# A change to a kernel

A Trainium2 kernel in Tile. Each change is traced through the code before it is run; then its result is given, and at the end why.

## The inputs

From the reference program:

~~~python
D_MODEL = 1024
BATCH = 1
SEQ = 1024
DEPTH = 1
DEC_BATCH = 8
DEC_SEQ = 1
PAST_LEN = 4096
PAGE_SIZE = 128
N_HEADS_A = 8
HEAD_DIM_A = 64
D_ATTN = N_HEADS_A * HEAD_DIM_A
DILATED_PATTERNS = ((128, 1), (512, 4), (2048, 16))
MAX_WINDOW = 2048
NUM_BUCKETS = 32
MAX_DISTANCE = 2048
N_HEADS_B = 16
HEAD_DIM_B = 64
D_INNER = N_HEADS_B * HEAD_DIM_B
N_SSM_GROUPS = 2
HEADS_PER_GROUP = N_HEADS_B // N_SSM_GROUPS
D_STATE = 128
CONV_WIDTH = 4
SSD_CHUNK = 128
D_XBC = D_INNER + 2 * N_SSM_GROUPS * D_STATE
D_MIX = D_ATTN + D_INNER
D_IN_PROJ = 3 * D_ATTN + D_INNER + D_XBC + N_HEADS_B
N_MEM = 256
N_HEADS_X = 4
HEAD_DIM_X = D_MODEL // N_HEADS_X
D_FF = ((8 * D_MODEL // 3 + 127) // 128) * 128
EPS = 1e-6
NEG_INF = -1e30
kernel_name = "hymba_dilated_ssd_macaron_step"
~~~

The reference program's inputs, by name, type and shape:

~~~text
x_prompt: float32 [1, 1024, 1024]
x_sample: float32 [8, 1, 1024]
cache_win_k: float32 [1, 8, 2048, 8, 64]
cache_win_v: float32 [1, 8, 2048, 8, 64]
cache_conv: float32 [1, 8, 3, 1536]
state_ssm: float32 [1, 8, 16, 64, 128]
cache_mem_k: float32 [1, 8, 256, 4, 256]
cache_mem_v: float32 [1, 8, 256, 4, 256]
mem_prompt: float32 [1, 256, 1024]
rel_bias: float32 [32, 8]
g_ffn1: float32 [1, 1024]
w1_gate: float32 [1, 1024, 2816]
w1_up: float32 [1, 1024, 2816]
w1_down: float32 [1, 2816, 1024]
g_mix: float32 [1, 1024]
w_in: float32 [1, 1024, 4112]
conv_w: float32 [1, 4, 1536]
conv_b: float32 [1, 1536]
dt_bias: float32 [1, 16]
a_log: float32 [1, 16]
d_skip: float32 [1, 16]
g_ssm: float32 [1, 1024]
w_out: float32 [1, 1536, 1024]
g_mem: float32 [1, 1024]
w_ck: float32 [1, 1024, 1024]
w_cv: float32 [1, 1024, 1024]
g_cross: float32 [1, 1024]
w_cq: float32 [1, 1024, 1024]
w_co: float32 [1, 1024, 1024]
g_ffn2: float32 [1, 1024]
w2_gate: float32 [1, 1024, 2816]
w2_up: float32 [1, 1024, 2816]
w2_down: float32 [1, 2816, 1024]
g_final: float32 [1024]
~~~

## The kernel

This version passes the check below. Parts that the changes do not touch are left out, as marked.

~~~python
import math
from contextlib import ExitStack, nullcontext
import numpy as np
import concourse.bass as bass
import concourse.tile as tile
from concourse import mybir
from concourse._compat import with_exitstack
F32 = mybir.dt.float32
F32R = mybir.dt.float32r
I32 = mybir.dt.int32
AF = mybir.ActivationFunctionType
OP = mybir.AluOpType
PSUM = bass.MemoryType.PSUM
DRAM = bass.MemoryType.DRAM
SEQ = 1024
NDEC = 8
T = SEQ + NDEC
DM = 1024
DFF = 2816
KD = DM // 128
EPS = 1e-6
NEG = -1e30
TGS = ((0, 344), (344, 344), (688, 344))
NTT = SEQ // 128
# ... lines 25 to 33 left out
def _shape_constants():
# ... lines 35 to 45 left out
    bd64 = ((r64 % 8)[:, None] == (np.arange(512) // 64)[None]).astype(np.float32)
    g64 = ((r64 // 8)[:, None] == np.arange(8)[None]).astype(np.float32)
    return {"hot": hot, "lnc": lncb, "bd64": bd64, "g64": g64}
@with_exitstack
def tile_step(ctx, tc, a, o, dbg=None):
# ... lines 51 to 54 left out
    dp = pool(name="scratch", bufs=1, space=DRAM)
    tp = pool(name="temps", bufs=2)
    rp = pool(name="rows", bufs=1)
    wp = pool(name="weights", bufs=3)
# ... lines 59 to 61 left out
    def A(name, dt=F32R):
        return ap.tile([128, T], dt, name=name, tag="A", bufs=16)
    def X(k, name="x", dt=F32):
        tag, bufs = (("x1", 4), ("x1", 4), ("x2", 2), ("x3", 2))[k // 2]
        return xp.tile([128, T], dt, name=name, tag=tag, bufs=bufs)
    def H(tag, name, dt=F32):
        return hp_.tile([128, 1040], dt, name=name, tag=tag, bufs=3)
    def tmp(name, tag=None, shape=(128, 344), dt=F32, bufs=None):
        return tp.tile(list(shape), dt, name=name, tag=tag or name, bufs=bufs)
    def sq_():
        return tmp("sq", bufs=4)
    def acc_():
        return tmp("acc", bufs=3)
    def tap(name, tiles, rows=128):
        if name in dbg:
            for i, t in enumerate(tiles):
                nc.sync.dma_start(dbg[name][i * rows:(i + 1) * rows], t)
    ip = cp.tile([128, 128], I32, name="ip")
    nc.gpsimd.iota(ip, pattern=[[1, 128]], base=0, channel_multiplier=-1)
    ident = cp.tile([128, 128], F32, name="ident")
    nc.vector.tensor_scalar(ident, ip, 0.0, None, op0=OP.is_equal)
# ... lines 83 to 86 left out
    one_g = cp.tile([128, 1], F32, name="one_g")
    nc.vector.memset(one_g, 1.0 / 512)
    st = {"weng": nc.vector}
    def boost():
        return tc.high_priority(offset=st["off"]) if st.get("off") else nullcontext()
    def phase(es, side="left", **pools):
        for key, bufs in pools.items():
            st["n"] = st.get("n", 0) + 1
            st[key] = es.enter_context(tc.tile_pool(name=f"{key}{st['n']}", bufs=bufs, side=side,
                                                    reuse_waits="tile"))
    pp = pool(name="psum", bufs=1, space=PSUM)
    def PD(name="pd"):
        return pp.tile([128, 512], F32, name=name, tag="d", bufs=3)
    def PT(name="pt"):
        return pp.tile([128, 4, 128], F32, name=name, tag="t", bufs=2)
    def PO(name="po"):
        return pp.tile([128, 512], F32, name=name, tag="o", bufs=1)
    flat = lambda p: p.rearrange("p a b -> p (a b)")
# ... lines 105 to 121 left out
    def gain(name, k):
        c = cols[name] + k
        return gv[:, c:c + 1]
    def rstd(out, ms):
        pn, n = out.shape
        v, y, w = (tmp(nm, shape=(128, 4), bufs=4)[:pn, :n] for nm in ("rs_v", "rs_y", "rs_w"))
        nc.vector.tensor_scalar(v, ms, EPS, None, op0=OP.add)
        nc.vector.tensor_scalar(w.bitcast(I32), v.bitcast(I32), 1, None, op0=OP.logical_shift_right)
        nc.vector.tensor_scalar(y.bitcast(I32), w.bitcast(I32), -1.0, float(0x5f3759df), op0=OP.mult, op1=OP.add)
        for i in range(3):
            nc.vector.scalar_tensor_tensor(w, y, -0.5, y, op0=OP.mult, op1=OP.mult)
            nc.vector.tensor_mul(w, w, v)
            nc.vector.scalar_tensor_tensor(out if i == 2 else y, w, 1.5, y, op0=OP.add, op1=OP.mult)
    QS = (0, 115, 229)
    def rstd_row(acc, one):
        p = PT("prow")
        pf = flat(p)
        for j, q in enumerate(QS):
            nc.tensor.matmul(pf[:115, 400 + j:401 + j], acc[:, q:q + 115], one, start=True, stop=True)
        c = tmp("rs_c", shape=(128, 4), bufs=4)
        rstd(c[:115, :3], pf[:115, 400:403])
        for j, q in enumerate(QS):
            nc.tensor.transpose(pf[:, q:q + 115], c[:115, j:j + 1].to_broadcast([115, 128]), ident[:115, :115])
        return pf[:, :344]
    def norm(g):
        return {"g": g, "xh": [A(f"xh{k}") for k in range(KD)], "xl": [A(f"xl{k}") for k in range(KD)],
                "acc": [acc_() for _ in TGS], "r": rp.tile([128, T], F32, name="r", tag="r")}
    def nstat(N, x, k, ti):
        t0, n = TGS[ti]
        s = slice(t0, t0 + n)
        acc = N["acc"][ti]
# ... lines 153 to 158 left out
    def nsplit(N, x, k, ti):
        t0, n = TGS[ti]
# ... lines 161 to 164 left out
    def wload(src, tags=("wh", "wl"), eng=None):
        with boost():
            own = tags[0] == "wh"
            raw = wp.tile([128, 1040], F32, name="wr", tag="wr", bufs=2)
            w = src.shape[1] * (src.shape[2] if len(src.shape) == 3 else 1)
            dst = raw[:, :w]
            if len(src.shape) == 3:
                dst = dst.rearrange("p (k c) -> p k c", c=src.shape[2])
            nc.sync.dma_start(dst, src)
            q = wp if own else st["dp"]
            hi = q.tile([128, 1024], F32R, name=tags[0], tag=tags[0], bufs=2 if own else 3)
            lo = q.tile([128, 1024], F32R, name=tags[1], tag=tags[1], bufs=2 if own else 3)
            nc.scalar.copy(hi[:, :w], raw[:, :w])
            e = eng or st["weng"]
            e.tensor_sub(lo[:, :w], raw[:, :w], hi[:, :w].bitcast(F32))
        return hi, lo
    def blk(W, k, n=128):
        return W[0][:, k * n:(k + 1) * n], W[1][:, k * n:(k + 1) * n]
    def dense(ps, prods):
        last, i = len(prods) * 3 - 1, 0
        for (wh, wl), (h, l) in prods:
            for w, v in ((wh, h), (wh, l), (wl, h)):
                nc.tensor.matmul(ps, w, v, start=i == 0, stop=i == last)
# ... lines 188 to 194 stand in the diff
            HH = {}
            for m in range(m0, m0 + c):
                G = first[0] if m == 0 else wload(cols_of(wg, m * 128))
                U = first[1] if m == 0 else wload(cols_of(wu, m * 128))
                hh, hl = H("ha", "hh", F32R)[:, :T], H("hb", "hl", F32R)[:, :T]
                HH[m] = (hh, hl)
                for t0, n in TGS:
                    s = slice(t0, t0 + n)
                    V = [(xh[k][:, s], xl[k][:, s]) for k in range(KD)]
                    pg = PD("pg")
                    dense(pg[:, :n], [(blk(G, k), V[k]) for k in range(KD)])
                    g1 = tmp("g1")
                    nc.vector.tensor_mul(g1, pg[:, :n], r[:, s])
                    nc.scalar.activation(g1, g1, AF.Silu)
                    pu = PD("pu")
                    dense(pu[:, :n], [(blk(U, k), V[k]) for k in range(KD)])
                    u1 = tmp("u1")
                    nc.vector.tensor_mul(u1, pu[:, :n], r[:, s])
# ... lines 213 to 218 stand in the diff
                s = slice(t0, t0 + n)
                for b in range(KD):
                    pd = PD("pd")
                    dense(pd[:, :n], [(blk(D[m], b), (HH[m][0][:, s], HH[m][1][:, s])) for m in range(m0, m0 + c)])
                    nc.vector.scalar_tensor_tensor(x[b][:, s], pd[:, :n], 0.5, x[b][:, s], op0=OP.mult, op1=OP.add)
                    if end:
                        fin(b, ti)
            m0 += c
# ... lines 227 to 232 stand in the diff
    r_scr = dp.tile([8, RP], F32, name="r_scr")
    u_scr = dp.tile([8, 128, RP], F32, name="u_scr")
    bd_scr = dp.tile([64, 385], F32, name="bd_scr")
    qd_scr = dp.tile([3, 8, 512], F32, name="qd_scr")
    sd_scr = dp.tile([8, 8], F32, name="sd_scr")
    dd_scr = dp.tile([32, 8], F32, name="dd_scr")
    bc_scr = dp.tile([2, 8, 256], F32, name="bc_scr")
    cq_scr = dp.tile([4, 8, 256], F32, name="cq_scr")
    mk_scr = dp.tile([DM, 256], F32, name="mk_scr")
    mv_scr = dp.tile([256, DM], F32, name="mv_scr")
    ph = ExitStack()
    phase(ph, dp=3)
    x = [X(k, f"x{k}") for k in range(KD)]
    N = norm("g_ffn1")
# ... lines 247 to 249 left out
    first = None
    for t3 in range(3):
        tiles = []
# ... lines 253 to 257 left out
        if t3 == 0:
            first = [wload(cols_of(a[w][0], 0)) for w in ("w1_gate", "w1_up")]
# ... lines 260 to 273 left out
        for t, n, xin in tiles:
            jk = st["dp"].tile([128, DM], F32, name="xjk", tag="dl")
# ... lines 276 to 281 left out
    hv = cp.tile([128, 2, 5, 6], F32, name="hv")
    gcv = gv[:, c0:c0 + 60].rearrange("p (i m) -> p i m", m=12)
    for g in range(2):
        for d, m, n in ((0, 4 * g, 4), (4, 8 + g, 1), (5, 10 + g, 1)):
            nc.vector.tensor_scalar(hv[:, g, :, d:d + n], gcv[:, :, m:m + n], 0.5, None, op0=OP.mult)
    rel = cp.tile([32, 8], F32, name="rel")
    nc.scalar.dma_start(rel, a["rel_bias"])
    for c in range(0, RP, 288):
        cs = slice(c, c + 288)
        hot, lnc, rb = acc_()[:32, :288], acc_()[:8, :288], sq_()[:8, :288]
        nc.scalar.dma_start(hot, a["hot"][:, cs])
        nc.scalar.dma_start(lnc, a["lnc"][:, cs])
# ... lines 294 to 296 left out
        nc.sync.dma_start(r_scr[:, cs], rb)
    for h in range(8):
        nc.sync.dma_start(u_scr[h], r_scr[h:h + 1].broadcast_to([128, RP]))
    rel8 = cp.tile([32, 8, 8], F32, name="rel8")
    nc.vector.tensor_copy(rel8, rel[:, None, :].to_broadcast([32, 8, 8]))
    for c, n in ((0, 192), (192, 193)):
        hot, rb = acc_()[:32, :n], sq_()[:64, :n]
        nc.scalar.dma_start(hot, a["hot"][:, RP + c:RP + c + n])
        p = PO("prb")
# ... lines 306 to 318 stand in the diff
    mx = ExitStack()
    phase(mx, mp=1)
    mp = st["mp"]
    st["weng"] = nc.gpsimd
    pre = ExitStack()
    def proj(N, W, evac, name="pj"):
        for t0, n in TGS:
            s = slice(t0, t0 + n)
            p = PD(name)
            dense(p[:, :n], [(blk(W, k), (N["xh"][k][:, s], N["xl"][k][:, s])) for k in range(KD)])
            with boost():
                evac(p[:, :n], s, n)
    r = M["r"]
    def qkv(hp):
        tag = "hb" if hp % 2 else "ha"
        q32, k32, v32 = (H(tag, nm)[:, :T] for nm in ("q32", "k32", "v32"))
        for i, (dst, sc) in enumerate(((q32, 0.125), (k32, 1.0), (v32, 1.0))):
            W = wload(cols_of(w_in, i * 512 + hp * 128))
            def ev(p, s, n, dst=dst, sc=sc):
                nc.vector.scalar_tensor_tensor(dst[:, s], p, sc, r[:, s], op0=OP.mult, op1=OP.mult)
            proj(M, W, ev, "pqkv")
        pd8 = PT("pd8")
        for i, v in enumerate((q32, k32, v32)):
            nc.tensor.transpose(pd8[:8, i], v[:, SEQ:T], ident)
        for i, n in ((0, 2), (2, 1)):
            c8 = acc_()[:8, :n * 128]
            nc.vector.tensor_copy(c8, flat(pd8)[:8, i * 128:(i + n) * 128])
# ... lines 346 to 361 stand in the diff
    wdt = pq.tile([128, KD, 16], F32, name="wdt")
    nc.sync.dma_start(wdt, cols_of(w_in, 4096, 16))
    wdr = pq.tile([128, KD, 32], F32R, name="wdr")
    nc.scalar.copy(wdr[:, :, 0:16], wdt)
    nc.vector.tensor_sub(wdr[:, :, 16:32], wdt, wdr[:, :, 0:16].bitcast(F32))
    dtb = pq.tile([128, 16], F32, name="dtb")
    nc.scalar.dma_start(dtb, a["dt_bias"].broadcast_to([128, 16]))
    alg = pq.tile([128, 16], F32, name="alg")
    nc.scalar.dma_start(alg, a["a_log"].broadcast_to([128, 16]))
    nal = mp.tile([128, 16], F32, name="nal")
    nc.scalar.activation(nal, alg, AF.Exp)
    nc.vector.tensor_scalar(nal, nal, -1.0, None, op0=OP.mult)
    dtk = mp.tile([128, 9, 16], F32, name="dtk")
    nc.vector.memset(dtk, 0.0)
    dfm = pq.tile([32, T], F32, name="dfm")
    for t0, n in TGS:
        s = slice(t0, t0 + n)
        p = PD("pdt")
        for i, v in enumerate(M["xh"] + M["xl"]):
            nc.tensor.matmul(p[:32, :n], wdr[:, i % KD, :], v[:, s], start=i == 0, stop=i == 2 * KD - 1)
# ... lines 382 to 396 left out
    nc.scalar.activation(e_, e_, AF.Exp, scale=-1.0)
# ... lines 398 to 433 left out
    at = ExitStack()
    phase(at, tq=1)
    tq = st["tq"]
    SL = lambda name, bufs, dt=F32: tq.tile([128, 1024], dt, name=name, tag=name, bufs=bufs)
    def attention(hp, q32, k32, v32):
# ... lines 439 to 454 left out
        for e in range(2):
# ... lines 456 to 469 left out
            for b in range(NTT):
# ... lines 471 to 479 left out
                nm = tmp("nm", shape=(128, 1), bufs=4)
# ... lines 481 to 485 left out
                th, tl = SL("th", 1, F32R), SL("tl", 1, F32R)
                for c in range(0, b + 1, 4):
# ... lines 488 to 492 left out
                    pf = flat(p)[:, :n * 128]
                    nc.scalar.copy(th[:, ss], pf)
                    nc.vector.tensor_sub(tl[:, ss], pf, th[:, ss].bitcast(F32))
# ... lines 496 to 498 left out
                for j in range(b + 1):
                    vc = slice(j * 128 + e * 64, j * 128 + e * 64 + 64)
                    kc = slice(j * 128, j * 128 + 128)
                    for i, (vv, tt) in enumerate(((vh, th), (vh, tl), (vl, th))):
                        nc.tensor.matmul(oc, vv[:, vc], tt[:, kc], start=j == 0 and i == 0, stop=j == b and i == 2)
                if b % 2:
                    og = acc_()[:64, :256]
                    nc.scalar.copy(og, po[:64, (b % 4 - 1) * 128:(b % 4 + 1) * 128])
                    nc.sync.dma_start(o_scr[h * 64:(h + 1) * 64, (b - 1) * 128:(b + 1) * 128], og)
    starts = []
    for hp in range(4):
        attention(hp, *heads[hp])
        starts.append(st["ps"])
        st["off"] = OFFA
        if hp < 3:
# ... lines 514 to 525 stand in the diff
    for i in range(2):
        nc.sync.dma_start(qk8[:8, i * 512:(i + 1) * 512], qd_scr[i])
    sd = tmp("sd", shape=(8, 8), bufs=1)
    nc.vector.tensor_mul(qk8[:8, :512], qk8[:8, :512], qk8[:8, 512:1024])
    nc.vector.tensor_reduce(sd, qk8[:8, :512].rearrange("b (h d) -> b h d", d=64), mybir.AxisListType.X, OP.add)
    nc.sync.dma_start(sd_scr, sd)
    def window(cache, b, j):
        dil = PATTERNS[j][1]
        return cache[0, b, 2048 - 128 * dil::dil].rearrange("p h d -> p (h d)")
    sc = mp.tile([128, 3, 64], F32, name="sc")
    hd = lambda t: t.rearrange("p (h d) -> p h d", d=64)
    for b in range(NDEC):
        ka, kb = H("hb", "ka"), H("hb", "kb")
        qb, k0, k12 = ka[:, :512], ka[:, 512:1024], kb[:, :1024]
        nc.sync.dma_start(qb, qd_scr[0, b:b + 1].broadcast_to([128, 512]))
        for j, dst in enumerate((k0, kb[:, :512], kb[:, 512:1024])):
# ... lines 542 to 545 left out
        nc.vector.tensor_reduce(sc[:, 0, b * 8:b * 8 + 8], hd(k0), mybir.AxisListType.X, OP.add)
# ... lines 547 to 559 left out
    nc.vector.tensor_scalar(nm64[:, 0:1], nm64[:, 0:1], -1.0, None, op0=OP.mult)
    nc.scalar.activation(S64, S64, AF.Exp, bias=nm64[:, 0:1], accum_out=nm64[:, 1:2])
    nc.vector.reciprocal(nm64[:, 1:2], nm64[:, 1:2])
    nc.vector.tensor_scalar(S64, S64, nm64[:, 1:2], None, op0=OP.mult)
    pz = [X(6, "pz"), X(7, "pz")]
    pzj = [t[:, i * 512:(i + 1) * 512].rearrange("p (b c) -> p b c", c=64) for t, i in ((pz[0], 0), (pz[0], 1), (pz[1], 0))]
    nc.vector.memset(pz[0][:, :1024], 0.0)
    nc.vector.memset(pz[1][:, :512], 0.0)
    p = PT("ppz")
    for j in range(3):
        nc.tensor.transpose(p[:, j, :64], S64[:, j * 128:(j + 1) * 128], ident[:64, :64])
    for j in range(3):
        diag = bass.AP(tensor=pzj[j].tensor, offset=pzj[j].offset, ap=[pzj[j].ap[0], [72, 8], [1, 8]])
        nc.vector.tensor_copy(diag, p[:, j, :64].rearrange("p (b h) -> p b h", h=8))
    g64 = cp.tile([64, 8], F32, name="g64")
    nc.scalar.dma_start(g64, a["g64"])
    gs = tmp("gs", shape=(64, 8), bufs=1)
    nc.vector.tensor_scalar(gs, g64, S64[:, 384:385], None, op0=OP.mult)
    p = PT("pgs")
    nc.tensor.transpose(p[:8, 0, :64], gs, ident[:64, :64])
    gsT = tmp("gsT", shape=(8, 64), bufs=1)
# ... lines 581 to 639 stand in the diff
                                                              ap=[[0, 64], [2, 8]]))
    hst = [None, None]
    b64 = lambda t, n=8: t[:, :, None].to_broadcast([128, n, 64])
    b128 = lambda t: t[:, None, :].to_broadcast([128, 8, 128])
    v8 = lambda t, n: t.rearrange("p (h n) -> p h n", n=n)
    def ssd(g, c):
        ck = slice(c * 128, (c + 1) * 128)
        B, C = xc[8 + g], xc[10 + g]
        hs = slice(g * 8, g * 8 + 8)
        bc = H("hb", "bc")[:, :1024]
        nc.sync.dma_start(bc, bass.AP(tensor=acs_scr.tensor, offset=acs_scr[c * 16 + g * 8].offset, ap=[[0, 128], [1, 1024]]))
        ac = acs[:, c, hs]
        E = sp.tile([128, 1024], F32, name="E", tag="E", bufs=2)
        for h in range(8):
            nc.scalar.activation(E[:, h * 128:(h + 1) * 128], bc[:, h * 128:(h + 1) * 128], AF.Relu, scale=-1.0,
                                 bias=ac[:, h:h + 1])
        nc.scalar.activation(E, E, AF.Exp, scale=-1.0)
        last = v8(bc, 128)[:, :, 127]
        dcy = tmp("dcy", shape=(128, 8), bufs=2)
# ... lines 659 to 686 left out
        py = PO("py")
        for j in range(4):
            for part in range(2 if c else 1):
                for e in range(2):
                    h = 2 * j + e
                    l = xd[j // 2][:, (h % 4) * 64:(h % 4 + 1) * 64] if part == 0 else hst[g][:, h * 64:(h + 1) * 64]
                    rr = E if part == 0 else bc
                    nc.tensor.matmul(py[e * 64:(e + 1) * 64, j * 128:(j + 1) * 128], l, rr[:, h * 128:(h + 1) * 128],
                                     start=part == 0, stop=part == 1 or not c, skip_group_check=True)
        for j in range(4):
            m = 4 * g + j
            nc.vector.scalar_tensor_tensor(xc[m][:, ck], xc[m][:, ck], dsk[:, m:m + 1], py[:, j * 128:(j + 1) * 128],
                                           op0=OP.mult, op1=OP.add)
        hn = sp.tile([128, 512], F32, name="hn", tag="hn", bufs=3)
# ... lines 701 to 703 left out
        else:
            nc.scalar.copy(hn, pst)
        hst[g] = hn
    def state_out(g):
        p = PT("phs")
        for j in range(4):
            nc.tensor.transpose(p[:, j], hst[g][:, j * 128:(j + 1) * 128], ident)
        sg = sp.tile([128, 1024], F32, name="hsg", tag="E", bufs=2)[:, :512].rearrange("p (j n) -> p j n", n=128)
        nc.scalar.copy(sg, p)
        st["late"] = nc.sync.dma_start(o[5][0, 0, g * 8:g * 8 + 8].rearrange("(j e) p n -> (e p) j n", e=2), sg).ins
# ... lines 714 to 735 stand in the diff
    cct = mp.tile([128, 6, NDEC, 3], F32, name="cct")
    ct = mp.tile([128, 6, NDEC], F32, name="ct")
    dtx = mp.tile([128, 4, NDEC], F32, name="dtx")
    yd = mp.tile([128, 4, NDEC], F32, name="yd")
    def dec_conv(g):
        cc_ = H("hb", "cch")[:24, :768]
        src = a["cache_conv"][0].rearrange("b i c -> (b i) c")
        for d, c, n in ((0, g * 512, 512), (512, 1024 + g * 128, 128), (640, 1280 + g * 128, 128)):
            nc.sync.dma_start(cc_[:, d:d + n], src[:, c:c + n])
        pf = flat(PT("pcc"))
        for m in range(6):
            nc.tensor.transpose(pf[:, m * 24:(m + 1) * 24], cc_[:, m * 128:(m + 1) * 128], ident[:24, :24])
        nc.vector.tensor_copy(cct.rearrange("p m b i -> p (m b i)"), pf[:, :144])
        wb = lambda i: hv[:, g, i, :, None].to_broadcast([128, 6, NDEC])
        xd = xcd[:, g]
        nc.vector.tensor_mul(xd, rawd[:, g], wb(4))
# ... lines 752 to 761 left out
        bcT = sq_()[:8, :256]
        nc.vector.tensor_copy(bcT, flat(p)[:8, :256])
        nc.sync.dma_start(bc_scr[g], bcT)
    def dec_ssm(g, b0):
        sv = H("hb", "sv")[:, :1024].rearrange("p (b j n) -> p b j n", b=2, n=128)
        hs = slice(g * 8, g * 8 + 8)
        for u in range(2):
            b = b0 + u
            nc.sync.dma_start(sv[:, u], a["state_ssm"][0, b, hs].rearrange("(j e) p n -> (e p) j n", e=2))
            bb = acc_()[:, :256]
            nc.sync.dma_start(bb, bc_scr[g, b:b + 1].broadcast_to([128, 256]))
            for j in range(4):
                t1 = tmp("t1", shape=(128, 128), bufs=2)
                nc.vector.tensor_scalar(t1, bb[:, :128], dtx[:, j, b:b + 1], None, op0=OP.mult)
                nc.vector.scalar_tensor_tensor(sv[:, u, j], sv[:, u, j], ddb[:, 1, g * 4 + j, b:b + 1], t1,
                                               op0=OP.mult, op1=OP.add)
                nc.vector.tensor_tensor_reduce(t1, sv[:, u, j], bb[:, 128:], 1.0, 0.0, OP.mult, OP.add, yd[:, j, b:b + 1])
            nc.sync.dma_start(o[11][0, b, hs].rearrange("(j e) p n -> (e p) j n", e=2), sv[:, u])
    def dec_out(g):
        nc.vector.tensor_mul(dtx, xcd[:, g, 0:4], dsk[:, g * 4:g * 4 + 4, None].to_broadcast([128, 4, NDEC]))
# ... lines 782 to 913 stand in the diff
        for m in range(KD):
            nsplit(N, x, m, ti)
    tap("x2", x)
    sp_.close()
    mx.close()
    w_cq, w_co = a["w_cq"][0], a["w_co"][0]
    r = N["r"]
    cc = ExitStack()
    phase(cc, cq=1)
    cq = st["cq"]
    acts = [None] * KD
    for h in range(4):
        qh = [H("ha", "qh", F32R)[:, :T] for _ in range(2)]
        ql = [H("hb", "ql", F32R)[:, :T] for _ in range(2)]
        cqd = cq.tile([8, 256], F32, name="cqd", tag="cqd", bufs=2)
        for d in range(2):
            W = wload(cols_of(w_cq, h * 256 + d * 128))
            def ev(p, s, n, d=d):
                q = tmp("g1")
                nc.vector.scalar_tensor_tensor(q, p, 1.0 / 16, r[:, s], op0=OP.mult, op1=OP.mult)
# ... lines 934 to 969 left out
        for mt in range(2):
# ... lines 971 to 976 left out
        nc.scalar.activation(S8, pf, AF.Exp, bias=nm8[:, 0:1], accum_out=nm8[:, 1:2])
# ... lines 978 to 982 left out
        for mt in range(2):
            nc.tensor.transpose(p[:, mt, :8], S8[:, mt * 128:(mt + 1) * 128], ident[:8, :8])
        for mt in range(2):
# ... lines 986 to 988 left out
        for b0 in (0, 4):
            for mt in range(2):
                vt = cached(a["cache_mem_v"], b0, mt)
# ... lines 992 to 1003 left out
        else:
            for d in range(2):
                h_, l_ = (t[:, SEQ:T] for t in acts[6 + d])
                nc.scalar.copy(h_, p[:, d, :8])
                nc.vector.tensor_sub(l_, p[:, d, :8], h_.bitcast(F32))
        for hf in range(2):
            pr = X(4, "cpr")[:, :1024].rearrange("p (j m) -> p j m", m=256)
            for tt in range(2):
# ... lines 1012 to 1019 left out
                nm = tmp("cnm", shape=(128, 2), bufs=4)
# ... lines 1021 to 1028 left out
            th = X(0, "cth", F32R)[:, :1024].rearrange("p (m t) -> p m t", t=512)
# ... lines 1030 to 1036 left out
            for d in range(2):
# ... lines 1038 to 1044 left out
                cs = slice(hf * 512, (hf + 1) * 512)
# ... lines 1046 to 1050 left out
                else:
                    h_, l_ = (t[:, cs] for t in acts[6 + d])
# ... lines 1053 to 1055 left out
    first = wload(cols_of(w_co, 0))
# ... lines 1057 to 1059 left out
    for k in range(6):
        ot = wp.tile([128, 1040], F32, name="cot", tag="wr", bufs=2)[:, :T]
        nc.sync.dma_start(ot, co_scr[k * 128:(k + 1) * 128])
        acts[k] = h_, l_ = A("coh"), A("col")
        nc.scalar.copy(h_, ot)
        nc.vector.tensor_sub(l_, ot, h_.bitcast(F32))
    N = norm("g_ffn2")
    for m in range(KD):
        W = first if m == 0 else wload(cols_of(w_co, m * 128))
        for ti, (t0, n) in enumerate(TGS):
# ... lines 1070 to 1076 left out
    first = [wload(cols_of(a[w][0], 0)) for w in ("w2_gate", "w2_up")]
    for ti in range(3):
# ... lines 1079 to 1081 left out
    phase(ph, dp=3)
# ... lines 1083 to 1085 left out
    def fin2(b, ti):
        t0, n = TG3[ti]
        s = slice(t0, t0 + n)
        if b == 0:
            sqs[ti] = ap.tile([128, T], F32, name="fsq", tag="A", bufs=16)
        acc = sqs[ti][:, :n]
# ... lines 1092 to 1136 left out
def kernel(**inputs):
# ... lines 1138 to 1148 left out
    for i, (shape, dtype) in enumerate(_OUTS):
        outs.append(nc.dram_tensor(f"out_{i}_dram", shape, mybir.dt.from_np(np.dtype(dtype)), kind="ExternalOutput").ap())
# ... lines 1151 to 1154 left out
~~~

## The check

Each version is built for the chip and then run in the instruction-level simulator with its race detector on. The run must end, and the outputs must be finite and agree with the reference within bounds. A version can fail by a data race, a semaphore race, a deadlock, NaN or inf, wrong values, a read of memory that it has not written, or a refusal by the build. The simulator fills memory that was never written with NaN and refuses most reads of bytes that still belong to an earlier tile. Tile gives a tile its slot at its first write; tiles of one tag take their slots in the order in which the code first writes them, while other ready work may be reordered; a deadlock over slots is found when the kernel is built.

## Change 1, to the kernel above

~~~diff
--- before.py
+++ after.py
@@ -188,7 +188,7 @@
                 i += 1
     def cols_of(w, c, n=128):
         return w.rearrange("(k p) n -> p k n", p=128)[:, :, c:c + n]
-    def ffn(x, N, wg, wu, wd, first, fin, chunks=(3, 3, 3, 3, 3, 3, 2, 2), last_tgs=TGS):
+    def ffn(x, N, wg, wu, wd, first, fin, chunks=(3, 3, 3, 3, 3, 3, 2, 2), last_tgs=TGS, mid=None):
         m0 = 0
         xh, xl, r = N["xh"], N["xl"], N["r"]
         for c in chunks:
@@ -213,6 +213,8 @@
                     nc.vector.tensor_mul(u1, u1, g1)
                     nc.scalar.copy(hh[:, s], u1)
                     nc.vector.tensor_sub(hl[:, s], u1, hh[:, s].bitcast(F32))
+                if mid:
+                    mid(m)
             D = {m: wload(wd[m * 128:(m + 1) * 128], ("dh", "dl")) for m in range(m0, m0 + c)}
             end = m0 + c == DFF // 128
             for ti, (t0, n) in enumerate(last_tgs if end else TGS):
@@ -227,6 +229,7 @@
     x_scr = dp.tile([DM, T], F32, name="x_scr")
     x2_scr = dp.tile([DM, T], F32, name="x2_scr")
     z_scr = dp.tile([DM, T], F32, name="z_scr")
+    xbc_scr = dp.tile([1536, SEQ], F32, name="xbc_scr")
     o_scr = dp.tile([512, T], F32, name="o_scr")
     co_scr = dp.tile([768, T], F32, name="co_scr")
     acs_scr = dp.tile([128, 128], F32, name="acs_scr")
@@ -306,13 +309,74 @@
         nc.tensor.matmul(p[:64, :n], rel8.rearrange("p b h -> p (b h)"), hot, start=True, stop=True)
         nc.scalar.copy(rb, p[:64, :n])
         nc.sync.dma_start(bd_scr[:, c:c + n], rb)
+    mT = [st["dp"].tile([128, 1024], F32R, name="mT", tag=tag).rearrange("p (k m) -> p k m", m=256)
+          for tag in ("dh", "dh", "dl", "dl")]
+    mTh, mTl = (lambda k: mT[k // 4][:, k % 4]), (lambda k: mT[2 + k // 4][:, k % 4])
+    for t in range(2):
+        mt = H("hb" if t else "ha", "mt")[:, :DM]
+        nc.sync.dma_start(mt, a["mem_prompt"][0, t * 128:(t + 1) * 128])
+        ms, rm = tmp("ms", shape=(128, 1), bufs=2), tmp("rm", shape=(128, 1), bufs=2)
+        jk = st["dp"].tile([128, DM], F32, name="mjk", tag="dl")
+        nc.scalar.activation(jk, mt, AF.Square, scale=1.0 / 32, accum_out=ms)
+        rstd(rm, ms)
+        nc.vector.tensor_scalar(mt, mt, rm, None, op0=OP.mult)
+        for hf in range(2):
+            p = PT("pmt")
+            for j in range(4):
+                k = hf * 4 + j
+                nc.tensor.transpose(p[:, j], mt[:, k * 128:(k + 1) * 128], ident)
+            for j in range(4):
+                k = hf * 4 + j
+                d = slice(t * 128, (t + 1) * 128)
+                nc.scalar.activation(mTh(k)[:, d], p[:, j], AF.Copy, scale=gain("g_mem", k))
+                nc.vector.scalar_tensor_tensor(mTl(k)[:, d], p[:, j], gain("g_mem", k), mTh(k)[:, d].bitcast(F32),
+                                               op0=OP.mult, op1=OP.subtract)
+    w_ck, w_cv = a["w_ck"][0], a["w_cv"][0]
+    def mem_k(m):
+        W = wload(cols_of(w_ck, m * 128))
+        p = PD("pmk")
+        dense(p[:, :256], [(blk(W, k), (mTh(k), mTl(k))) for k in range(KD)])
+        mk32 = sq_()[:, :256]
+        nc.scalar.copy(mk32, p[:, :256])
+        nc.sync.dma_start(mk_scr[m * 128:(m + 1) * 128], mk32)
+        p = PT("pmkt")
+        for t in range(2):
+            nc.tensor.transpose(p[:, t], mk32[:, t * 128:(t + 1) * 128], ident)
+        mkt = acc_()[:, :256]
+        nc.scalar.copy(mkt, flat(p)[:, :256])
+        nc.sync.dma_start(o[6][0, 0].rearrange("(t p) h d -> p t (h d)", p=128)[:, :, m * 128:(m + 1) * 128],
+                          mkt.rearrange("p (t d) -> p t d", d=128))
+    def mem_v(q4):
+        Ws = [wload(w_cv[i * 512:(i + 1) * 512].rearrange("(k p) n -> p k n", p=128)[:, :, q4 * 256:(q4 + 1) * 256])
+              for i in range(2)]
+        for t in range(2):
+            p = PD("pmv")
+            i = 0
+            for k in range(KD):
+                wh_, wl_ = blk(Ws[k // 4], k % 4, 256)
+                mh_, ml_ = mTh(k)[:, t * 128:(t + 1) * 128], mTl(k)[:, t * 128:(t + 1) * 128]
+                for l_, r_ in ((mh_, wh_), (mh_, wl_), (ml_, wh_)):
+                    nc.tensor.matmul(p[:, :256], l_, r_, start=i == 0, stop=i == 23)
+                    i += 1
+            mv32 = sq_()[:, :256]
+            nc.scalar.copy(mv32, p[:, :256])
+            rows, cs = slice(t * 128, (t + 1) * 128), slice(q4 * 256, (q4 + 1) * 256)
+            nc.sync.dma_start(o[7][0, 0].rearrange("m h d -> m (h d)")[rows, cs], mv32)
+            nc.sync.dma_start(mv_scr[rows, cs], mv32)
+    def mid1(m):
+        if m == 0:
+            for i in range(KD):
+                mem_k(i)
+        if m == 1:
+            for i in range(4):
+                mem_v(i)
     M = norm("g_mix")
     def fin1(b, ti):
         nsplit(M, x, b, ti)
         nstat(M, x, b, ti)
         if ti == 2:
             nc.sync.dma_start(x_scr[b * 128:(b + 1) * 128], x[b])
-    ffn(x, N, a["w1_gate"][0], a["w1_up"][0], a["w1_down"][0], first, fin1)
+    ffn(x, N, a["w1_gate"][0], a["w1_up"][0], a["w1_down"][0], first, fin1, mid=mid1)
     tap("x1", x)
     ph.close()
     w_in = a["w_in"][0]
@@ -346,16 +410,37 @@
             nc.sync.dma_start(qd_scr[i:i + n, :, hp * 128:(hp + 1) * 128].rearrange("i b c -> b i c"),
                               c8.rearrange("b (i c) -> b i c", c=128))
         return q32, k32, v32
-    def z_block(m):
-        W = wload(cols_of(w_in, 1536 + m * 128))
+    rawd = mp.tile([128, 2, 6, NDEC], F32, name="rawd")
+    def conv_block(m):
+        W = wload(cols_of(w_in, 2560 + m * 128))
+        gg, mi = (m // 4, m % 4) if m < 8 else (m % 2, 4 + (m >= 10))
+        hw = lambda i: hv[:, gg, i + 1, mi:mi + 1]
+        prev = [None]
         def ev(p, s, n):
-            zr = tmp("g1")
-            nc.vector.scalar_tensor_tensor(zr, p, 0.5, r[:, s], op0=OP.mult, op1=OP.mult)
-            th = tmp("u1")
-            nc.scalar.activation(th, zr, AF.Tanh)
-            nc.vector.scalar_tensor_tensor(th, th, 1.0, zr, op0=OP.add, op1=OP.mult)
-            nc.sync.dma_start(z_scr[m * 128:(m + 1) * 128, s], th)
-        proj(M, W, ev, "pzz")
+            raw = tq.tile([128, 347], F32, name="xr", tag="xr", bufs=2)
+            if s.start:
+                nc.vector.tensor_copy(raw[:, 0:3], prev[0][:, 344:347])
+            else:
+                nc.vector.memset(raw[:, 0:3], 0.0)
+            prev[0] = raw
+            nc.vector.tensor_mul(raw[:, 3:347], p, r[:, s])
+            c = min(n, SEQ - s.start)
+            cv, th = tmp("g1")[:, :c], tmp("u1")[:, :c]
+            nc.scalar.activation(cv, raw[:, 3:3 + c], AF.Identity, scale=hw(3), bias=hv[:, gg, 0, mi:mi + 1])
+            for i in range(3):
+                nc.vector.scalar_tensor_tensor(cv, raw[:, i:i + c], hw(i), cv, op0=OP.mult, op1=OP.add)
+            nc.scalar.activation(th, cv, AF.Tanh)
+            nc.vector.scalar_tensor_tensor(cv, th, 1.0, cv, op0=OP.add, op1=OP.mult)
+            nc.sync.dma_start(xbc_scr[m * 128:(m + 1) * 128, s.start:s.start + c], cv)
+            if c < n:
+                nc.vector.tensor_copy(rawd[:, gg, mi], raw[:, 3 + c:3 + n])
+                q = PD("pcv")
+                nc.tensor.transpose(q[:11, :128], raw[:, c:c + 11], ident)
+                cvo = tq.tile([16, 128], F32, name="cvo", tag="cvo", bufs=2)[:11]
+                nc.scalar.copy(cvo, q[:11, :128])
+                nc.sync.dma_start(o[4][0, 0][:, m * 128:(m + 1) * 128], cvo[0:3])
+                nc.sync.dma_start(o[10][0, :, 2, m * 128:(m + 1) * 128], cvo[3:11])
+        proj(M, W, ev, "pxbc")
     heads = {0: qkv(0)}
     phase(pre, pq=1)
     pq = st["pq"]
@@ -514,12 +599,15 @@
             heads[hp + 1] = qkv(hp + 1)
         st["off"] = 0
     st["off"] = OFFA
-    for hp, ms in ((1, (0, 1)), (2, (2, 3, 4)), (3, (5, 6, 7))):
+    for hp, ms in ((0, (8, 10)), (1, (0, 1)), (2, (2, 3, 9)), (3, (11, 4, 5, 6, 7))):
         with tc.issue_after(starts[hp]):
             for m in ms:
-                z_block(m)
+                conv_block(m)
     st["off"] = 0
     at.close()
+    sp_ = ExitStack()
+    phase(sp_, sp=1)
+    sp = st["sp"]
     for i, out in ((1, o[8]), (2, o[9])):
         nc.sync.dma_start(out[0, :, 0].rearrange("b h d -> b (h d)"), qd_scr[i])
     qk8 = H("hb", "qk8")
@@ -581,59 +669,42 @@
     nc.vector.tensor_copy(gsT, p[:8, 0, :64])
     v8_ = H("hb", "v8")
     nc.sync.dma_start(v8_[:8, :512], qd_scr[2])
-    pod = pp.tile([128, 1024], F32, name="pod", tag="S", bufs=1)
-    nc.tensor.matmul(pod[:64, :512], gsT, v8_[:8, :512], start=True, stop=False)
-    for i in range(12):
-        vt = H("hb", "vt")
+    pod = PD("pod")
+    nc.tensor.matmul(pod[:64], gsT, v8_[:8, :512], start=True, stop=False)
+    def pod_step(i):
+        vt = X(4, "vt")
         for u in range(2):
             b, j = divmod(i * 2 + u, 3)
             vs = vt[:, u * 512:(u + 1) * 512]
             nc.sync.dma_start(vs, window(a["cache_win_v"], b, j))
-            nc.tensor.matmul(pod[:64, :512], pzj[j][:, b], vs, start=False, stop=i * 2 + u == 23)
-    bo = H("hb", "bo")
-    bd64, od = bo[:64, :512], bo[:64, 512:1024]
-    nc.sync.dma_start(bd64, a["bd64"])
-    nc.vector.tensor_mul(od, pod[:64, :512], bd64)
-    p = PT("pod2")
-    for hp in range(4):
-        nc.tensor.matmul(p[:, hp, :8], od[:, hp * 128:(hp + 1) * 128], g64, start=True, stop=True)
-    odT = tmp("odT", shape=(128, 4, 8), bufs=1)
-    nc.vector.tensor_copy(odT, p[:, :, :8])
-    for hp in range(4):
-        nc.sync.dma_start(o_scr[hp * 128:(hp + 1) * 128, SEQ:T], odT[:, hp])
-    sp_ = ExitStack()
-    phase(sp_, sp=1)
-    sp = st["sp"]
+            nc.tensor.matmul(pod[:64], pzj[j][:, b], vs, start=False, stop=i * 2 + u == 23)
+    def pod_end():
+        bo = H("hb", "bo")
+        bd64, od = bo[:64, :512], bo[:64, 512:1024]
+        nc.sync.dma_start(bd64, a["bd64"])
+        nc.vector.tensor_mul(od, pod[:64], bd64)
+        p = PT("pod2")
+        for hp in range(4):
+            nc.tensor.matmul(p[:, hp, :8], od[:, hp * 128:(hp + 1) * 128], g64, start=True, stop=True)
+        odT = tmp("odT", shape=(128, 4, 8), bufs=1)
+        nc.vector.tensor_copy(odT, p[:, :, :8])
+        for hp in range(4):
+            nc.sync.dma_start(o_scr[hp * 128:(hp + 1) * 128, SEQ:T], odT[:, hp])
     xc = [None] * 12
-    rawd = mp.tile([128, 2, 6, NDEC], F32, name="rawd")
+    NS = 1
     xcd = mp.tile([128, 2, 6, NDEC], F32, name="xcd")
-    def conv_block(m):
-        W = wload(cols_of(w_in, 2560 + m * 128))
-        gg, mi = (m // 4, m % 4) if m < 8 else (m % 2, 4 + (m >= 10))
-        raw = H("ha", "raw")[:, :3 + T]
-        nc.vector.memset(raw[:, 0:3], 0.0)
+    def conv_in(m):
+        xm = xc[m] = X(m, f"xs{m}") if m < 8 else sp.tile([128, T], F32, name=f"bc{m}", tag="bc4", bufs=3)
+        nc.sync.dma_start(xm[:, :SEQ], xbc_scr[m * 128:(m + 1) * 128])
+    def z_block(m):
+        W = wload(cols_of(w_in, 1536 + m * 128))
         def ev(p, s, n):
-            nc.vector.tensor_mul(raw[:, s.start + 3:s.stop + 3], p, r[:, s])
-        proj(M, W, ev, "pxbc")
-        with boost():
-            nc.vector.tensor_copy(rawd[:, gg, mi], raw[:, 3 + SEQ:3 + T])
-            p = PD("pcv")
-            nc.tensor.transpose(p[:11, :128], raw[:, SEQ:SEQ + 11], ident)
-            cvo = sq_()[:11, :128]
-            nc.scalar.copy(cvo, p[:11, :128])
-            nc.sync.dma_start(o[4][0, 0][:, m * 128:(m + 1) * 128], cvo[0:3])
-            nc.sync.dma_start(o[10][0, :, 2, m * 128:(m + 1) * 128], cvo[3:11])
-            xm = xc[m] = X(m, f"xs{m}") if m < 8 else sp.tile([128, T], F32, name=f"bc{m}", tag="bc4", bufs=4)
-            cv = xm[:, :SEQ]
-            hw = lambda i: hv[:, gg, i + 1, mi:mi + 1]
-            nc.scalar.activation(cv, raw[:, 3:3 + SEQ], AF.Identity, scale=hw(3), bias=hv[:, gg, 0, mi:mi + 1])
-            for i in range(3):
-                nc.vector.scalar_tensor_tensor(cv, raw[:, i:i + SEQ], hw(i), cv, op0=OP.mult, op1=OP.add)
-            for c in (0, 344, 688):
-                n = min(344, SEQ - c)
-                th = sq_()[:, :n]
-                nc.scalar.activation(th, cv[:, c:c + n], AF.Tanh)
-                nc.vector.scalar_tensor_tensor(cv[:, c:c + n], th, 1.0, cv[:, c:c + n], op0=OP.add, op1=OP.mult)
+            zr, th = sq_(), sq_()
+            nc.vector.scalar_tensor_tensor(zr, p, 0.5, r[:, s], op0=OP.mult, op1=OP.mult)
+            nc.scalar.activation(th, zr, AF.Tanh)
+            nc.vector.scalar_tensor_tensor(th, th, 1.0, zr, op0=OP.add, op1=OP.mult)
+            nc.sync.dma_start(z_scr[m * 128:(m + 1) * 128, s], th)
+        proj(M, W, ev, "pzz")
     dsk = mp.tile([128, 8], F32, name="dsk")
     for e in range(2):
         nc.scalar.dma_start(dsk[e * 64:(e + 1) * 64], bass.AP(tensor=a["d_skip"].tensor, offset=a["d_skip"].offset + e,
@@ -714,22 +785,20 @@
     def gate(g, ti):
         t0, n = TGS[ti]
         s = slice(t0, t0 + n)
-        acc = None
-        for j in range(4):
-            m = 4 * g + j
-            zt = acc_()
-            nc.sync.dma_start(zt, z_scr[m * 128:(m + 1) * 128, s])
-            nc.gpsimd.tensor_mul(xc[m][:, s], xc[m][:, s], zt)
-            q = sq_()
-            nc.scalar.activation(q, xc[m][:, s], AF.Square)
-            if j:
-                nc.gpsimd.tensor_add(acc, acc, q)
-            else:
-                acc = q
-        rg = rstd_row(acc, one_g)
-        for j in range(4):
-            m = 4 * g + j
-            nc.vector.tensor_mul(xc[m][:, s], xc[m][:, s], rg)
+        zs = []
+        for u in range(2):
+            zt = H("ha", "zt")[:, :2 * n].rearrange("p (j t) -> p j t", t=n)
+            m = 4 * g + 2 * u
+            nc.sync.dma_start(zt, z_scr[m * 128:(m + 2) * 128, s].rearrange("(j p) t -> p j t", p=128))
+            for j in range(2):
+                nc.gpsimd.tensor_mul(xc[m + j][:, s], xc[m + j][:, s], zt[:, j])
+                nc.scalar.activation(zt[:, j], xc[m + j][:, s], AF.Square)
+            zs.append(zt)
+        nc.gpsimd.tensor_add(zs[0], zs[0], zs[1])
+        acc = zs[0][:, 0]
+        nc.gpsimd.tensor_add(acc, acc, zs[0][:, 1])
+        nc.scalar.copy(rg[g][:, s], rstd_row(acc, one_g))
+        for m in range(4 * g, 4 * g + 4):
             nc.scalar.activation(yh[m][:, s], xc[m][:, s], AF.Copy, scale=gain("g_ssm", m))
             nc.vector.scalar_tensor_tensor(yl[m][:, s], xc[m][:, s], gain("g_ssm", m), yh[m][:, s].bitcast(F32),
                                            op0=OP.mult, op1=OP.subtract)
@@ -782,132 +851,92 @@
         nc.vector.tensor_add(yd, yd, dtx)
         for j in range(4):
             nc.vector.tensor_copy(xc[4 * g + j][:, SEQ:T], yd[:, j])
-    yh, yl = [None] * 8, [None] * 8
+    yh, yl, rg = [None] * 8, [None] * 8, [None] * 2
     for m in (8, 10, 0, 1, 2, 3):
-        conv_block(m)
+        conv_in(m)
+    PB = ((0, 1, 2, 3), (4, 5, 6), (7, 8, 9), (10, 11))
     dec_conv(0)
     for c in range(NTT):
+        if c < len(PB):
+            for i in PB[c]:
+                pod_step(i)
         ssd(0, c)
+        if c == len(PB) - 1:
+            pod_end()
         if c % 2:
             dec_ssm(0, c - 1)
     dec_out(0)
     state_out(0)
+    for m in (9, 11, 4, 5, 6, 7):
+        conv_in(m)
     st["off"] = OFFB
-    for m in (9, 11, 4, 5, 6, 7):
-        conv_block(m)
+    for m in range(4):
+        z_block(m)
     st["off"] = 0
-    nc.sync.dma_start(o[10][0, :, 0:2], a["cache_conv"][0, :, 1:3])
-    mts = []
-    for t in range(2):
-        mt = wp.tile([128, 1040], F32, name="mt", tag="wr", bufs=2)[:, :DM]
-        nc.sync.dma_start(mt, a["mem_prompt"][0, t * 128:(t + 1) * 128])
-        ms, rm = tmp("ms", shape=(128, 3), bufs=2), tmp("rm", shape=(128, 1), bufs=2)
-        for hf in range(2):
-            nc.scalar.activation(PD("pjk"), mt[:, hf * 512:(hf + 1) * 512], AF.Square, scale=1.0 / 32, accum_out=ms[:, hf:hf + 1])
-        nc.vector.tensor_add(ms[:, 2:3], ms[:, 0:1], ms[:, 1:2])
-        rstd(rm, ms[:, 2:3])
-        nc.vector.tensor_scalar(mt, mt, rm, None, op0=OP.mult)
-        mts.append(mt)
-    mT = [A("mT", F32R)[:, :1024].rearrange("p (k m) -> p k m", m=256) for _ in range(4)]
-    mTh, mTl = (lambda k: mT[k // 4][:, k % 4]), (lambda k: mT[2 + k // 4][:, k % 4])
-    for t, mt in enumerate(mts):
-        for hf in range(2):
-            p = PD("pmt").rearrange("p (a b) -> p a b", b=128)
-            for j in range(4):
-                k = hf * 4 + j
-                nc.tensor.transpose(p[:, j], mt[:, k * 128:(k + 1) * 128], ident)
-            for j in range(4):
-                k = hf * 4 + j
-                d = slice(t * 128, (t + 1) * 128)
-                nc.scalar.activation(mTh(k)[:, d], p[:, j], AF.Copy, scale=gain("g_mem", k))
-                nc.vector.scalar_tensor_tensor(mTl(k)[:, d], p[:, j], gain("g_mem", k), mTh(k)[:, d].bitcast(F32),
-                                               op0=OP.mult, op1=OP.subtract)
-    mw = A("mw", F32)
-    nc.vector.memset(mw[:, 1024:T], 0.0)
-    mws = [0]
-    def mslot():
-        mws[0] = (mws[0] + 1) % 4
-        return mw[:, mws[0] * 256:mws[0] * 256 + 256]
     dec_conv(1)
-    for m in range(8):
-        yh[m], yl[m] = A(f"yh{m}"), A(f"yl{m}")
     for c in range(NTT):
+        if c == NS:
+            for m in range(4, 8):
+                z_block(m)
         ssd(1, c)
-        if c == 1:
-            gate(0, 0)
-        if c == 3:
-            gate(0, 1)
-            gate(1, 0)
-        if c == 5:
-            gate(0, 2)
-            gate(1, 1)
         if c % 2 == 0:
             dec_ssm(1, c)
+    if NS >= NTT:
+        for m in range(4, 8):
+            z_block(m)
     dec_out(1)
     state_out(1)
-    gate(1, 2)
-    tap("ygn", xc[:8])
-    w_ck, w_cv = a["w_ck"][0], a["w_cv"][0]
-    for m in range(KD):
-        W = wload(cols_of(w_ck, m * 128))
-        p = PD("pmk")
-        dense(p[:, :256], [(blk(W, k), (mTh(k), mTl(k))) for k in range(KD)])
-        mk32 = mslot()
-        nc.scalar.copy(mk32, p[:, :256])
-        nc.sync.dma_start(mk_scr[m * 128:(m + 1) * 128], mk32)
-        p = PD("pmkt").rearrange("p (a b) -> p a b", b=128)
-        for t in range(2):
-            nc.tensor.transpose(p[:, t], mk32[:, t * 128:(t + 1) * 128], ident)
-        mkt = mslot()
-        nc.scalar.copy(mkt, flat(p)[:, :256])
-        nc.sync.dma_start(o[6][0, 0].rearrange("(t p) h d -> p t (h d)", p=128)[:, :, m * 128:(m + 1) * 128],
-                          mkt.rearrange("p (t d) -> p t d", d=128))
-    for q4 in range(4):
-        Ws = [wload(w_cv[i * 512:(i + 1) * 512].rearrange("(k p) n -> p k n", p=128)[:, :, q4 * 256:(q4 + 1) * 256])
-              for i in range(2)]
-        for t in range(2):
-            p = PD("pmv")
-            i = 0
-            for k in range(KD):
-                wh_, wl_ = blk(Ws[k // 4], k % 4, 256)
-                mh_, ml_ = mTh(k)[:, t * 128:(t + 1) * 128], mTl(k)[:, t * 128:(t + 1) * 128]
-                for l_, r_ in ((mh_, wh_), (mh_, wl_), (ml_, wh_)):
-                    nc.tensor.matmul(p[:, :256], l_, r_, start=i == 0, stop=i == 23)
-                    i += 1
-            mv32 = mslot()
-            nc.scalar.copy(mv32, p[:, :256])
-            rows, cs = slice(t * 128, (t + 1) * 128), slice(q4 * 256, (q4 + 1) * 256)
-            nc.sync.dma_start(o[7][0, 0].rearrange("m h d -> m (h d)")[rows, cs], mv32)
-            nc.sync.dma_start(mv_scr[rows, cs], mv32)
+    nc.sync.dma_start(o[10][0, :, 0:2], a["cache_conv"][0, :, 1:3])
     w_out = a["w_out"][0]
-    def wout(m):
-        return (wload(w_out[:512].rearrange("(k p) n -> p k n", p=128)[:, :, m * 128:(m + 1) * 128]),
-                wload(w_out[512:].rearrange("(k p) n -> p k n", p=128)[:, :, m * 128:(m + 1) * 128]))
-    first = wout(0)
-    x = [X(k, f"x{k}") for k in range(KD)]
-    for k in range(KD):
-        nc.sync.dma_start(x[k], x_scr[k * 128:(k + 1) * 128])
+    big = lambda nm: sp.tile([128, T], F32R, name=nm, tag="bc4", bufs=3)
+    rg[0] = sp.tile([128, T], F32, name="rg0", tag="rg0", bufs=1)
+    for m in range(4):
+        yh[m], yl[m] = A(f"yh{m}"), A(f"yl{m}")
+    for ti in range(3):
+        gate(0, ti)
     oh, ol = [], []
     for k in range(4):
         ot = wp.tile([128, 1040], F32, name="ot", tag="wr", bufs=2)[:, :T]
-        with tc.issue_after(st["late"]):
-            nc.sync.dma_start(ot, o_scr[k * 128:(k + 1) * 128])
-        tap(f"o{k}", [ot])
-        h_, l_ = (H(tag, nm, F32R)[:, :T] if k < 3 else sp.tile([128, T], F32R, name=nm, tag="bc4", bufs=4)
-                  for nm, tag in (("oh", "ha"), ("ol", "hb")))
+        nc.sync.dma_start(ot, o_scr[k * 128:(k + 1) * 128])
+        h_, l_ = A("oh"), A("ol")
         nc.scalar.copy(h_, ot)
         nc.vector.tensor_sub(l_, ot, h_.bitcast(F32))
         oh.append(h_)
         ol.append(l_)
-    acts = list(zip(oh + yh, ol + yl))
+    x = [None] * KD
+    def wout_a(m):
+        W = wload(w_out[:1024].rearrange("(k p) n -> p k n", p=128)[:, :, m * 128:(m + 1) * 128])
+        x[m] = X(m, f"x{m}")
+        nc.sync.dma_start(x[m], x_scr[m * 128:(m + 1) * 128])
+        for t0, n in TGS:
+            s = slice(t0, t0 + n)
+            p = PD("pwo")
+            dense(p[:, :n], [(blk(W, k), (oh[k][:, s], ol[k][:, s])) for k in range(4)])
+            nc.vector.tensor_add(x[m][:, s], x[m][:, s], p[:, :n])
+            p = PD("pwa")
+            dense(p[:, :n], [(blk(W, 4 + k), (yh[k][:, s], yl[k][:, s])) for k in range(4)])
+            t_ = sq_()
+            nc.vector.tensor_mul(t_, p[:, :n], rg[0][:, s])
+            nc.gpsimd.tensor_add(x[m][:, s], x[m][:, s], t_)
+    for m in range(4):
+        wout_a(m)
+    for m in range(4, 8):
+        yh[m], yl[m] = (H(tag, nm, F32R)[:, :T] if m < 7 else big(nm) for nm, tag in (("yh", "ha"), ("yl", "hb")))
+    rg[1] = big("rg1").bitcast(F32)
+    for ti in range(3):
+        gate(1, ti)
+    for m in range(4, 8):
+        wout_a(m)
     N = norm("g_cross")
     for m in range(KD):
-        W0, W1 = first if m == 0 else wout(m)
+        W = wload(w_out[1024:].rearrange("(k p) n -> p k n", p=128)[:, :, m * 128:(m + 1) * 128])
         for ti, (t0, n) in enumerate(TGS):
             s = slice(t0, t0 + n)
-            p = PD("pwo")
-            dense(p[:, :n], [(blk(W0, k) if k < 4 else blk(W1, k - 4), (acts[k][0][:, s], acts[k][1][:, s])) for k in range(12)])
-            nc.vector.tensor_add(x[m][:, s], x[m][:, s], p[:, :n])
+            p = PD("pwb")
+            dense(p[:, :n], [(blk(W, k), (yh[4 + k][:, s], yl[4 + k][:, s])) for k in range(4)])
+            t_ = sq_()
+            nc.vector.tensor_mul(t_, p[:, :n], rg[1][:, s])
+            nc.gpsimd.tensor_add(x[m][:, s], x[m][:, s], t_)
             nstat(N, x, m, ti)
         nc.sync.dma_start(x2_scr[m * 128:(m + 1) * 128], x[m])
     for ti in range(3):
~~~

### Trace

1. Hunks in order.
- `ffn` gains `mid=None`, and `mid(m)` runs after each m's gate/up work.
- DRAM scratch `xbc_scr` [1536, SEQ] is added.
- The memory key/value work moves into ffn 1: `mT` in tags dh/dl, `mt` in ha/hb, `mem_k`/`mem_v` on wh/wl, PD, PT, sq and acc.
- `conv_block` moves beside the attention, with `xr` and `cvo` in `tq` and results sent to `xbc_scr`. `rawd` moves earlier.
- The issue list becomes (8,10), (0,1), (2,3,9), (11,4,5,6,7), and `sp` opens earlier.
- `pod` moves from tag S to PD, and `vt` from hb to `X(4)`. `pod_step`/`pod_end` run inside `ssd(0, c)`.
- `conv_in` loads `xc`; `bc4` falls from 4 to 3 buffers; `z_block` uses sq.
- `gate` uses two `zt` tiles of tag ha and `rg`.
- The tail is rewritten: A tiles for yh/yl 0..3 and oh/ol, ha/hb/bc4 tiles for yh/yl 4..7, and the output projection in three parts.

2. Can `mT` starve the down weights? Tag dh has 3 slots and `mT` takes two. In dl the first writes run mjk(t0), mTl0, mTl1, mjk(t1). The fourth takes mjk(t0)'s slot, which is free once the Square activation ends. The first chunk has m = 0, 1, 2. `mem_k` runs at m = 0 and `mem_v` at m = 1, both before `D = {m: wload(...` for that chunk, so D[1] needs only the release after `mem_v(3)`. No cycle.

3. Weights during `mid1`: tag wh has 2 slots, and `first` holds both at m = 0. `mid(m)` stands after the TGS loop, so G and U have had their last reads. `mem_v` loads two weights and uses both before the next pair. That works.

4. `M = norm("g_mix")` names three acc tiles, but slots come at first write, which is in `fin1` at the last chunk. The `mkt = acc_()` tiles of `mem_k` come and go earlier.

5. `conv_block` column arithmetic: n = 344 each trip.
- s.start = 0: `raw[:, 0:3]` is zeroed and c = 344.
- s.start = 344: columns 344:347 of the previous tile, which are its last three values, are copied; c = 344.
- s.start = 688: c = min(344, 336) = 336. `rawd` receives raw[339:347], the 8 decode columns. The transpose takes raw[336:347], 11 columns covering positions 1021..1023 and the 8 decode values.

`xr` has 2 buffers. The third trip takes the first tile's slot after the second trip's copy and the first's taps have read it. The stores cover 344 + 344 + 336 = 1024 columns of `xbc_scr`.

6. Are all `xbc_scr` rows written before `conv_in`? The list 8, 10, 0, 1, 2, 3, 9, 11, 4, 5, 6, 7 is all twelve blocks. Columns SEQ:T of xc[0..7] are written in `dec_out` by `xc[4 * g + j][:, SEQ:T]`, ahead of each gate.

7. `pod` holds one of three PD slots from its first matmul until `od` is formed in `pod_end` at c = 3. Steps 0..11 are all issued by then: 4 + 3 + 3 + 2 = 12. `vt` in x2 is free of `pz` in x3, and `conv_in(4)` to `conv_in(7)` come later. `pod[:64]` is a whole 512-column bank, so no other group shares it.

8. `bc4` with 3 slots: blocks 8 and 10, then 9. Block 11 takes block 8's slot after `ssd(0, 7)`. Later rg1, yh7 and yl7 take three slots after group 1 ends. Each wait is on earlier work.

9. A has 16 slots. M's sixteen tiles are last read by the z and earlier blocks. Then yh/yl 0..3 take eight and oh/ol take eight, exactly 16. `norm("g_cross")` first writes its A tiles after the last loop, when these have been read. x1 passes from xs0..3 to x[0..3] after `gate(0, 2)`.

10. Tag ha in the tail. `H` gives `bufs=3`. The users are `zt = H("ha", "zt")`, two per `gate` call, and yh[4], yh[5], yh[6] from `H(tag, nm, F32R)[:, :T] if m < 7` with `("yh", "ha")`. Does this fit over three gate calls?

Group 0 first: its yh are A tiles, so ha carries only `zt`, two per call, all freed once the row statistics are made. Nothing sticks.

Group 1, `gate(1, 0)`: the two zt tiles take two slots. They are last read by the gpsimd adds and the `rstd_row` matmuls, before `nc.scalar.copy(rg[g][:, s], ...)`. Then the loop m = 4..7 first writes yh[4], yh[5], yh[6]. One slot is free and the two zt slots come free, so all three are filled. ha now holds yh4, yh5, yh6.

`gate(1, 1)`: the first statement in its u loop loads `zt` by `nc.sync.dma_start(zt, z_scr[...])`, a first write needing an ha slot. All three are held.

11. When is a yh slot given back? A tile is released after its last accessor. For yh[4..6] that is `dense(p[:, :n], [(blk(W, k), (yh[4 + k][:, s], ...` in the final m loop, at m = 7 and ti = 2. It reads columns 688:1032, which `gate(1, 2)` writes. `gate(1, 2)` follows `gate(1, 1)`, and both need `zt` in ha first.

So `zt` of `gate(1, 1)` waits for yh's release. That release waits for the projection, which waits for the yh writes of `gate(1, 1)` and `gate(1, 2)`, and those wait for `zt`. This is a closed cycle.

12. Can another order escape it? First writes within a tag follow code order, so the later zt tiles cannot go ahead of yh4..6. Even if they could, all four of them would have to come and go before any second yh took its slot, yet code order puts yh's first write in `gate(1, 0)`. Tag hb holds yl4..6 and has no competing user in these gates, so it is not a second fault. yh is one full-T tile, not one per column group, so no partial release helps.

13. Remaining places. `gate`'s gpsimd operands are all SBUF tiles. `rg` is copied from PSUM by the scalar engine, which may read PSUM. The `x` additions on gpsimd take `t_` from SBUF, not the PSUM product. Pool totals around `tq`, which grows by 2816 + 1024 bytes, cannot be formed because other sizes are left out.

14. Weighing: the ha cycle in `gate(1, 1)` is certain on every schedule, and it is met when slots are assigned at build. No other place gave a fault. The forecast is a deadlock over slots found by the build.

Verdict before the run: it deadlocks (chance of passing: 3 in 100).

### Result

The version deadlocked.

~~~text
DeadlockException: Deadlock detected!
Tile x4_16227 (needed by I-16228, InstDMACopy from kernel.py::910) is waiting for a slot of tag 'x2' of pool 'resid' (bufs=2); all of that tag's slots are held by xs4_13977, xs5_13979.
Tile x6_16423 (needed by I-16424, InstDMACopy from kernel.py::910) is waiting for a slot of tag 'x3' of pool 'resid' (bufs=2); all of that tag's slots are held by xs6_13981, xs7_13983.
Tile zt_16129 (needed by I-16130, InstDMACopy from kernel.py::792) is waiting for a slot of tag 'ha' of pool 'hidden' (bufs=3); all of that tag's slots are held by yh_16074, yh_16076, yh_16078.
Tile wh_16419 (needed by I-16421, InstTensorCopy from kernel.py::177) is waiting for a slot of tag 'wh' (without tag= or offset=, a tile's tag is its name) of pool 'weights' (bufs=2); all of that tag's slots are held by wh_16223, wh_16321.
Tile wr_16633 (needed by I-16634, InstDMACopy from kernel.py::173) is waiting for a slot of tag 'wr' (without tag= or offset=, a tile's tag is its name) of pool 'weights' (bufs=2); all of that tag's slots are held by wr_16417, wr_16515.
Tile pwa_16303 (needed by I-16304, InstMatmult from kernel.py::187) is waiting for a slot of tag 'd' of pool 'psum' (bufs=3); all of that tag's slots are held by pwo_16229, pwo_16259, pwo_16289.
If the tiles on a line above must be live at the same time, raise bufs= for their tag or give some of them another tag.
  line 1180, in kernel: with tile.TileContext(nc, schedule_with_timeline_sim=True) as tc:
~~~

## Trying a fix

Steps 10 to 12 found it: zt_16129 is the ha tile of `gate(1, 1)`, and yh_16074, yh_16076 and yh_16078 are yh[4] to yh[6], filling bufs=3. The x2, x3, wh, wr and d lines are work queued behind that gate. `zt` needs slots outside ha and hb.

~~~diff
--- before.py
+++ after.py
@@ -788,5 +788,5 @@
         zs = []
         for u in range(2):
-            zt = H("ha", "zt")[:, :2 * n].rearrange("p (j t) -> p j t", t=n)
+            zt = sp.tile([128, 1024], F32, name="zt", tag="E", bufs=2)[:, :2 * n].rearrange("p (j t) -> p j t", t=n)
             m = 4 * g + 2 * u
             nc.sync.dma_start(zt, z_scr[m * 128:(m + 2) * 128, s].rearrange("(j p) t -> p j t", p=128))
~~~

Every gate now runs after `state_out(1)`, when the printed users of tag E are finished, and `sp` stays open through the gates. One gate holds two tiles of 688 columns in two slots of 1024, freed before the next gate needs them, so yh may keep ha. Tag E keeps its size, so no space is added. The remaining risk is a fault in the moved work or the cross attention that the deadlock hid; it seems modest. Chance of passing: 82 in 100.

The patched version passed the check.

The run confirms the cause and shows that the deadlock hid no second fault that this check finds; it does not prove space or timing for other slot counts, and the patched version was not run on a chip. The patch cures the fault and keeps the whole change. It gives up the third slot that let a group 0 `gate` load its first `zt` while the gate before still held two. No other printed place needs the same mend.

## Why change 1 failed

The rule that decides the case is Tile's: a tile keeps its slot until its last accessor, and tiles of one tag are first written in code order. Before the change these lines shared no tag. `gate` took its short-lived `zt` from `acc_()`, while all eight yh and yl pairs were A tiles with 16 slots, so a later gate never waited for a tile that it still had to write.

On a chip. The build stops while the instructions are being ordered, so no program exists and nothing reaches a chip.

The trace in hindsight. Steps 10 and 11 decided it. Step 1's "`pod_step`/`pod_end` run inside `ssd(0, c)`" is false: the loop over c calls `pod_step(i)` before `ssd(0, c)`, and `pod_end()` after it at c = 3. Nothing in the verdict rests on it. The doubt on space in step 13 rested on omitted sizes; the patched version leaves `xr` and `cvo` as they are and passes, so the space is there.

To carry over. When a loop body both takes short-lived tiles and writes part of long-lived tiles in the same tag, count the slots on every trip after the first: if the long-lived ones leave fewer slots than the trip must hold at once, and their last reader needs that trip or a later one, the build deadlocks.
